# A change to a kernel

A Trainium2 kernel in Tile for eight cores. Each change is traced through the code before it is run; then its result is given, and at the end why.

## The inputs

From the reference program:

~~~python
D_MODEL = 2048
BATCH = 1
SEQ = 256
DEPTH = 1
HEAD_DIM = 64
ATTN_WIDTH = D_MODEL // 2
N_Q_HEADS = ATTN_WIDTH // HEAD_DIM
N_KV_HEADS = N_Q_HEADS // 4
GQA_GROUP = N_Q_HEADS // N_KV_HEADS
N_BRANCH = 3
CMP_LEN = 32
CMP_STRIDE = 16
CMP_OVERLAP = CMP_LEN // CMP_STRIDE
SLC_LEN = 64
SLC_TOPK = 16
WINDOW = 512
Q_BLOCK = 64
CONV_CHANNELS = D_MODEL - ATTN_WIDTH
CONV_TAPS = 31
D_MIX = ATTN_WIDTH + CONV_CHANNELS
D_FF = ((8 * D_MODEL // 3 + 255) // 256) * 256
FFN_CONV_TAPS = 3
N_BUCKETS = 32
MAX_DISTANCE = 128
NORM_EPS = 1e-6
NEG_INF = -1e30
Q_COLS = ATTN_WIDTH
KV_COLS = N_BRANCH * 2 * N_KV_HEADS * HEAD_DIM
GATE_COLS = N_BRANCH * N_Q_HEADS
CONV_IN_COLS = 2 * CONV_CHANNELS
IN_COLS = Q_COLS + KV_COLS + GATE_COLS + CONV_IN_COLS
kernel_name = "hymba_nsa_conformer_convffn"
_drawn_inputs = setup_float32
def setup_float32(seed: int = 0) -> dict:
    key = jax.random.key(0)
    ks = jax.random.split(key, 18)
    f32 = jnp.float32
    nrm = lambda k, shape, s: jax.random.normal(k, shape, f32) * s
    return {
        "x": nrm(ks[0], (BATCH, SEQ, D_MODEL), 1.0),
        "rel_bias": nrm(ks[1], (N_BUCKETS, N_Q_HEADS), 0.5),
        "mix_norm_g": 1.0 + nrm(ks[2], (DEPTH, D_MODEL), 0.02),
        "w_in": nrm(ks[3], (DEPTH, D_MODEL, IN_COLS), D_MODEL ** -0.5),
        "cmp_pos": nrm(ks[4], (DEPTH, 2, CMP_LEN, HEAD_DIM), 0.1),
        "cmp_w1": nrm(ks[5], (DEPTH, 2, CMP_LEN * HEAD_DIM, HEAD_DIM), (CMP_LEN * HEAD_DIM) ** -0.5),
        "cmp_w2": nrm(ks[6], (DEPTH, 2, HEAD_DIM, HEAD_DIM), HEAD_DIM ** -0.5),
        "conv_w": nrm(ks[7], (DEPTH, CONV_TAPS, CONV_CHANNELS), CONV_TAPS ** -0.5),
        "conv_b": nrm(ks[8], (DEPTH, CONV_CHANNELS), 0.01),
        "conv_ln_g": 1.0 + nrm(ks[9], (DEPTH, CONV_CHANNELS), 0.02),
        "conv_ln_b": nrm(ks[10], (DEPTH, CONV_CHANNELS), 0.01),
        "w_out": nrm(ks[11], (DEPTH, D_MIX, D_MODEL), D_MIX ** -0.5),
        "ffn_norm_g": 1.0 + nrm(ks[12], (DEPTH, D_MODEL), 0.02),
        "w_up": nrm(ks[13], (DEPTH, D_MODEL, 2 * D_FF), D_MODEL ** -0.5),
        "ffn_conv_w": nrm(ks[14], (DEPTH, FFN_CONV_TAPS, 2 * D_FF), FFN_CONV_TAPS ** -0.5),
        "ffn_conv_b": nrm(ks[15], (DEPTH, 2 * D_FF), 0.01),
        "w_down": nrm(ks[16], (DEPTH, D_FF, D_MODEL), D_FF ** -0.5),
        "final_norm_g": 1.0 + nrm(ks[17], (D_MODEL,), 0.02),
    }
def setup_float32(seed=0):
    import zlib
    import numpy as np
    out = dict(_drawn_inputs(seed))
    spreads = {}
    factors = {'mix_norm_g': 5.15,
     'conv_b': 19.758,
     'conv_ln_g': 18.777,
     'conv_ln_b': 38.337,
     'ffn_norm_g': 4.195,
     'ffn_conv_b': 21.42,
     'final_norm_g': 22.551,
     'cmp_pos': 3.05}
    for name, (base, spread) in spreads.items():
        noise = np.random.default_rng([zlib.crc32(name.encode()), seed]).standard_normal(out[name].shape)
        drawn = base * np.exp(spread * noise) if base else spread * noise
        out[name] = __import__('jax').numpy.asarray(drawn.astype(out[name].dtype))
    for name, factor in factors.items():
        out[name] = (out[name] * factor).astype(out[name].dtype)
    return out
def setup_inputs():
    return {k: jnp.asarray(v).astype(jnp.bfloat16) for k, v in setup_float32(0).items()}
~~~

## The kernel

This version passes the check below. Parts that the changes do not touch are left out, as marked.

~~~python
import math
import ml_dtypes
import numpy as np
import concourse.bass as bass
import concourse.tile as tile
from concourse import mybir
BF = mybir.dt.bfloat16
F32 = mybir.dt.float32
ALU = mybir.AluOpType
ACT = mybir.ActivationFunctionType
AX = mybir.AxisListType
GROUPS = [list(range(8))]
EPS = 1e-6
NEG = -1e30
D = 2048
KT = 16
QC = 128
KVC = 192
FFH = 704
NB = 32
def input_shard_spec():
    ax = ("core_a", "core_b", "hbm")
    return {
        "rel_bias": (None, ax),
        "conv_w": (None, None, ax),
        "conv_b": (None, ax),
        "conv_ln_g": (None, ax),
        "conv_ln_b": (None, ax),
    }
def _buckets(dist):
    n = np.maximum(dist, 0)
    nf = np.maximum(n, 1).astype(np.float32)
    half = NB // 2
    ratio = np.log(nf / np.float32(half)).astype(np.float32) / np.float32(math.log(128 / half))
    large = np.minimum(half + (ratio * np.float32(NB - half)).astype(np.int32), NB - 1)
    return np.where(n < half, n, large)
def _const_bf16():
    c = np.zeros((128, 640), np.float32)
    c[:, 0:128] = np.eye(128)
    c[:, 128:256] = np.eye(128)[::-1]
    dist = 255 - np.arange(384)
    buck = _buckets(dist)
    for m in range(384):
        if dist[m] >= 0:
            c[buck[m], 256 + m] = 1.0
        else:
            c[32, 256 + m] = 1.0
    return c.astype(ml_dtypes.bfloat16)
def _const_f32():
    c = np.zeros((128, 132), np.float32)
    grp = np.arange(128) // 8
    c[:, 0:128] = (grp[:, None] == grp[None, :]).astype(np.float32) / 2048.0
    c[:, 128] = (np.arange(128) >= 31).astype(np.float32)
    c[:, 129] = EPS * 256.0
    return c
def kernel(tc: tile.TileContext, ins: dict, outs: list) -> None:
    nc = tc.nc
    V, S, G, T, Y = nc.vector, nc.scalar, nc.gpsimd, nc.tensor, nc.sync
    cb_d = nc.inline_tensor(_const_bf16(), name="const_b")
    cf_d = nc.inline_tensor(_const_f32(), name="const_f")
    rscr = nc.dram_tensor("rscr", [2, 384], BF)
    x_d = ins["x"][0]
    win = ins["w_in"][0].rearrange("(k p) n -> p k n", p=128)
    wup_d = ins["w_up"][0].rearrange("(k p) n -> p k n", p=128)
    out_d = outs[0][0]
    E_ = mybir.EngineType
    ORDERED = {E_.PE, E_.DVE, E_.Activation, E_.Pool, E_.SP}
# ... lines 68 to 71 left out
    ):
        def st(name, shape, dt=BF, tag=None, bufs=1):
            if tag:
                return sb.tile(shape, dt, name=name, tag=tag, bufs=bufs)
            return sb.tile(shape, dt, name=name)
        turn = [0]
        def bank(shape, dt=F32, name="bank", at=None):
            if at is None:
                at = (turn[0] + 2) % 8
                turn[0] += 1
            return pp.tile(shape, dt, name=name, tag=f"bank{at}")
        def mm(out, lhsT, rhs, start, stop):
            return T.matmul(out, lhsT=lhsT, rhs=rhs, start=start, stop=stop, skip_group_check=True)
        def gate_on(load, inst):
            tc.add_manual_dep(load.ins, inst.ins.name,
                              mybir.DependencyInfo(mybir.DependencyClass.Sync, mybir.DependencyReason.DATA),
                              reason="leave the DMA engines to the exchange")
        ident = st("ident", [128, 128])
        anti_t = st("anti", [128, 128])
        onehot_t = st("onehot", [33, 384])
        cf = st("cf", [128, 4], F32)
        anti = anti_t[:]
        onehot = onehot_t[:]
        valid0 = cf[:, 0:1]
        kvm = st("kvm", [128, 2, 8, 64])
        kva = st("kva", [128, 2, 8, 64])
        stm = [st(f"stm{t}", [128, 6], F32) for t in range(2)]
        sta = [st(f"sta{t}", [128, 8, 6], F32) for t in range(2)]
        mixA = [st(f"mixA{t}", [128, 128]) for t in range(2)]
        mixB = [st(f"mixB{t}", [128, 128]) for t in range(2)]
        gA = [st(f"gA{t}", [128, 8, 128]) for t in range(2)]
        gB = [st(f"gB{t}", [128, 8, 128]) for t in range(2)]
        h2m = [st(f"h2m_{j}", [128, 2, 128]) for j in range(2)]
# ... lines 105 to 109 left out
        fw = (130, 64, 67)
        fo = [st(f"fo_{j}", [128, w], F32) for j, w in enumerate(fw)]
        fa0 = st("fa_0", [128, 8, 130], F32)
        fa1 = st("fa_1", [128, 8, 131], F32)
        fa = [fa0[:], fa1[:, :, 0:64], fa1[:, :, 64:131]]
        coll = tc.collective(
            replica_groups=GROUPS,
            shared_outs=[kva[:], sta[0][:], sta[1][:], gA[0][:], gA[1][:], gB[0][:], gB[1][:], h2a[:], ssa1[:]]
            + [a[0:64] if i == 5 else a[:] for i, a in enumerate(acta)] + fa,
            sems=22,
        )
        with coll as cc, tc.manual_schedule(engines=ORDERED):
            xt = [st(f"x_{t}", [128, D], tag="xo", bufs=2) for t in range(2)]
            Y.dma_start(out=xt[0][:], in_=x_d[0:128, :])
            Y.dma_start(out=ident[:], in_=cb_d[:, 0:128])
            gmr = st("gmr", [16, 128])
            Y.dma_start(out=gmr[:], in_=ins["mix_norm_g"][0].rearrange("(k p) -> k p", p=128))
            Y.dma_start(out=onehot, in_=cb_d[0:33, 256:640])
            Y.dma_start(out=xt[1][:], in_=x_d[128:256, :])
            pid = Y.partition_id()
            gpid = G.partition_id()
            kind = (pid + 7) // 8 + (pid + 6) // 8 + (pid // 4) * 2 - (pid + 2) // 8 + ((pid + 1) // 8) * 2
            wkv = st("wkv", [128, KT, 256], tag="wo")
            for i in range(4):
                Y.dma_start(out=wkv[:, 4 * i:4 * i + 4, :],
                            in_=win[:, 4 * i:4 * i + 4, bass.ds(kind * 256 + 1024, 256)])
            Y.dma_start(out=anti, in_=cb_d[:, 128:256])
            Y.dma_start(out=cf[:], in_=cf_d[:, 128:132])
            wq = st("wq", [128, KT, QC], tag="wq")
            for i in range(4):
                Y.dma_start(out=wq[:, 4 * i:4 * i + 4, :],
                            in_=win[:, 4 * i:4 * i + 4, bass.ds(pid * QC, QC)])
            wcv = st("wcv", [128, KT, 256], tag="wA")
            wcv_loads = []
            wg = st("wg", [128, KT, 6])
            for i, hh in ((0, 0), (0, 1), (1, 1), (2, 1), (3, 1), (1, 0), (2, 0), (3, 0), (-1, 0)):
                if i < 0:
                    wcv_loads.append(Y.dma_start(out=wg[:], in_=win[:, :, bass.ds(pid * 6 + 2560, 6)]))
                else:
                    wcv_loads.append(
                        Y.dma_start(out=wcv[:, 4 * i:4 * i + 4, 128 * hh:128 * hh + 128],
                                    in_=win[:, 4 * i:4 * i + 4, bass.ds(pid * 128 + (2608 + 1024 * hh), 128)]))
            w1 = st("w1", [128, 32, 128], tag="wB")
            w2k = st("w2k", [128, 128])
            w2v = st("w2v", [128, 64])
            relx = st("relx", [33, 2])
            ssx = st("ssx", [128, 2, 2], F32)
            mh = st("mh", [128, 2], F32)
            qz = st("qz", [128, 2, 256])
            hs = st("hs", [128, 384])
            pc = st("pc", [128, 2, 128])
            up = st("up", [128, 30 + 256])
            sc = st("sc", [128, 2, 2, 15], F32)
            ones = st("ones", [128, 128])
            warm = st("warm", [128, 1], F32)
            V.memset(ones[:], 1.0)
            V.memset(warm[:], 0.0)
            S.activation(out=warm[:], in_=warm[:], func=ACT.Exp)
            V.memset(relx[32:33, :], NEG)
            V.memset(ssx[:], 0.0)
            V.memset(mh[:], -0.5)
            for i in range(2):
                Y.dma_start(out=w1[64 * i:64 * i + 64, :, 64 * i:64 * i + 64],
                            in_=ins["cmp_w1"][0, i].rearrange("(l d) e -> d l e", d=64))
            wo = st("wo", [128, KT, 256], tag="wo")
            wo_d = ins["w_out"][0].rearrange("(k p) n -> p k n", p=128)
            Y.dma_start(out=wo[:, 0:8, :], in_=wo_d[:, 0:8, bass.ds(pid * 256, 256)])
            xres = st("xres", [128, 2, 256])
            gffr = st("gffr", [2, 128])
            Y.dma_start(out=gffr[:], in_=ins["ffn_norm_g"][0, bass.ds(pid * 256, 256)].rearrange("(c p) -> c p", c=2))
            wol = Y.dma_start(out=wo[:, 8:16, :], in_=wo_d[:, 8:16, bass.ds(pid * 256, 256)])
            wpa = st("wpa", [128, KT, 2, 256])
            wpb = st("wpb", [128, KT, 2, 448])
            wup_loads = []
            for k in range(0, KT, 4):
                for hh in (1, 0):
                    wup_loads.append(
                        Y.dma_start(out=wpa[:, k:k + 4, hh, :],
                                    in_=wup_d[:, k:k + 4, bass.ds(pid * FFH + 5632 * hh, 256)]))
            for k in range(0, KT, 2):
                for hh in (1, 0):
                    wup_loads.append(
                        Y.dma_start(out=wpb[:, k:k + 2, hh, :],
                                    in_=wup_d[:, k:k + 2, bass.ds(pid * FFH + 5632 * hh + 256, 448)]))
            gfi = st("gfi", [128, 256])
            Y.dma_start(out=gfi[:], in_=ins["final_norm_g"][bass.ds(pid * 256, 256)].unsqueeze(0).to_broadcast([128, 256]))
            cvr = st("cvr", [34, 128])
            posr = st("posr", [32, 2, 64])
# ... lines 198 to 206 left out
            rsx = st("rsx", [128, 2], F32)
            rsh = st("rsh", [128, 2], F32)
            xj = st("xj", [128, D], tag="xno")
            xj2 = st("xj2", [128, D], tag="xno")
            xT = st("xT", [128, KT, 256], tag="xT")
            H = 960
            bw0 = bank([128, 4, 128])
            b0 = bank([128, 128], BF)
            xb = [[bank([128, 4, 128], BF) for _ in range(4)], [bank([128, 6, 128], BF) for _ in range(3)]]
            def xslot(t, k):
                return xb[0][k // 4][:, k % 4, :] if t == 0 else xb[1][k // 6][:, k % 6, :]
            def xpose(t):
                for k in range(KT):
                    T.transpose(xslot(t, k), xt[t][:, k * 128:(k + 1) * 128], ident[:])
            def evac(t):
                T_ = slice(t * 128, (t + 1) * 128)
                n = (4, 6)[t]
                for k in range(12, 16) if t == 0 else range(6):
                    S.activation(out=xT[:, k, T_], in_=xslot(t, k), func=ACT.Copy, scale=gmT[:, k:k + 1])
                for b in range(3) if t == 0 else (1, 2):
                    k0, k1 = n * b, min(n * b + n, 16)
                    V.tensor_tensor(out=xT[:, k0:k1, T_], in0=xb[t][b][:, 0:k1 - k0, :],
                                    in1=gmT[:, k0:k1].unsqueeze(2).to_broadcast([128, k1 - k0, 128]), op=ALU.mult)
            for _ in range(7):
                mm(bw0[:], ones[:], ones[:].unsqueeze(1).to_broadcast([128, 4, 128]), True, True)
            S.activation(out=xj[:], in_=xt[0][:], func=ACT.Square, accum_out=ssx[:, 0, 0:1])
            T.transpose(b0[:, 0:16], gmr[:], ident[0:16, 0:16])
            V.tensor_copy(gmT[:], b0[:, 0:16])
            ssm = st("ssm", [128, 2], F32)
            def rs_x(t):
                C = slice(t, t + 1)
                if t:
                    V.tensor_tensor(out=ssx[:, 1, 0:1], in0=ssx[:, 1, 0:1], in1=ssx[:, 1, 1:2], op=ALU.add)
                V.tensor_scalar(out=ssm[:, C], in0=ssx[:, t, 0:1], scalar1=1.0 / D, scalar2=EPS, op0=ALU.mult,
                                op1=ALU.add)
                G.tensor_tensor(out=rsx[:, C], in0=ssm[:, C], in1=mh[:, C], op=ALU.pow)
            xpose(0)
# ... lines 244 to 263 left out
            def kv0(k0, k1):
                for k in range(k0, k1):
                    mm(bkv0[:], xT[:, k, 0:128], wkv[:, k, :], k == 0, k == KT - 1)
            def kv1(n0, n1):
                for n in range(n0, n1):
                    k = seq1[n]
                    for e in range(2):
                        mm(bkv1[e][:], xT[:, k, 128:256], wkv[:, k, 128 * e:128 * e + 128], n == 0, n == KT - 1)
# ... lines 272 to 280 left out
            dgr = st("dgr", [128, 2, 2, 128])
            def split_diag(dst, scale):
                for t in range(2):
                    V.tensor_scalar(out=dst[:, 0, t, :], in0=ident[:], scalar1=scale[:, t:t + 1], scalar2=None, op0=ALU.mult)
                    V.scalar_tensor_tensor(out=dst[:, 1, t, :], in0=ident[:], scalar=scale[:, t:t + 1], in1=dst[:, 0, t, :],
                                           op0=ALU.mult, op1=ALU.subtract)
            def rows(dst, src):
                for i in range(2):
                    mm(dst, ones[:], src[:, i].rearrange("p t f -> p (t f)"), i == 0, i == 1)
# ... lines 290 to 299 left out
            def twice(ap, n):
                return ap.rearrange("p (h f) -> p h f", f=64).unsqueeze(2).to_broadcast([128, n, 2, 64])
# ... lines 302 to 310 left out
            inc = cc.remote_dma_broadcast_einops(kva[:], kvm[:], remote_sem=cc.sems[0],
                                                 rearrange="R p t S f -> S p t R f")
            cc.wait_inc(cc.sems[0], inc, acquire=[kva[:]])
            G.memset(w2k[:], 0.0)
            G.memset(w2v[:], 0.0)
            G.memset(up[:, 0:30], 0.0)
            G.tensor_scalar(out=rsh[:], in0=rsx[:], scalar1=0.5, scalar2=None, op0=ALU.mult)
            G.dma_start(out=w2k[0:64, 0:64], in_=ins["cmp_w2"][0, 0])
            G.dma_start(out=w2k[0:64, 64:128], in_=ins["cmp_w2"][0, 0])
            G.dma_start(out=w2v[64:128, :], in_=ins["cmp_w2"][0, 1])
            for hh in range(2):
                G.dma_start(out=fcr[0:3, hh * FFH:(hh + 1) * FFH],
                            in_=ins["ffn_conv_w"][0, :, bass.ds(gpid * FFH + 5632 * hh, FFH)])
                G.dma_start(out=fcr[3:4, hh * FFH:(hh + 1) * FFH],
                            in_=ins["ffn_conv_b"][:, bass.ds(gpid * FFH + 5632 * hh, FFH)])
            dg = st("dg", [128, 32, 128], tag="wC")
            def diag(eng, k0, k1):
                for k in range(k0, k1):
                    src = cvh if k < 31 else cvT
                    if eng is S:
                        S.activation(out=dg[:, k, :], in_=ident[:], func=ACT.Copy, scale=src[:, k:k + 1])
                    else:
                        eng.tensor_scalar(out=dg[:, k, :], in0=ident[:], scalar1=src[:, k:k + 1], scalar2=None,
                                        op0=ALU.mult)
            diag(S, 0, 4)
# ... lines 336 to 338 left out
            for t in range(2):
                G.tensor_copy(xres[:, t, :], xt[t][:, bass.ds(gpid * 256, 256)])
            def conv_mm(hh, k0, k1):
                for k in range(k0, k1):
                    mm(bcv[hh][:], wcv[:, k, hh * 128:(hh + 1) * 128], xT[:, k, :], k == 0, k == KT - 1)
            def value_mm(t, k0, k1):
                for k in range(k0, k1):
                    mm(bval[t][:], wcv[:, k, 0:128], xT[:, k, t * 128:(t + 1) * 128], k == 0, k == KT - 1)
            thg = st("thg", [128, 256])
            gr = st("gr", [128, 256], F32)
# ... lines 349 to 353 left out
            brb = bank([128, 256])
            bk = bank([128, 3, 256], BF)
            bval = [bank([128, 128])]
            bcv = [None, bank([128, 256])]
            for k in range(KT):
                mm(bq[:], wq[:, k, :], xT[:, k, :], k == 0, k == KT - 1)
            rows(brb[:], dgr)
            rb = st("rb", [128, 256], F32)
            S.copy(out=rb[:], in_=brb[:])
            for h in range(2):
                V.scalar_tensor_tensor(out=qz[64 * h:64 * h + 64, h, :], in0=bq[64 * h:64 * h + 64, :], scalar=0.125,
                                       in1=rb[64 * h:64 * h + 64, :], op0=ALU.mult, op1=ALU.mult)
            diag(V, 21, 25)
            bs0 = bank([128, 2, 2, 128])
            bs1 = [bank([128, 2, 256]) for _ in range(2)]
            for h in range(2):
                for i in range(2):
                    mm(bs0[:, h, i, :], anti, rr[:, h, 128:256], h == 0 and i == 0, False)
            for h in range(2):
                for i in range(2):
                    mm(bs1[h][:, i, :], anti, rr[:, h, :], i == 0, False)
            for i in (1, 2, 0):
                for t in range(2):
                    T.transpose(bk[:, i, t * 128:(t + 1) * 128], kva[:, t, 2 * i:2 * i + 2, :].rearrange("p a b -> p (a b)"),
                                ident[:])
            S.copy(out=kT[:], in_=bk[:, 1:3, :])
            S.copy(out=tokT[:], in_=bk[:, 0, :])
            diag(S, 4, 10)
            value_mm(0, 0, 4)
            conv_mm(1, 0, 6)
            misc = bank([128, 512])
            bg = misc[:, 0:12].rearrange("p (t c) -> p t c", t=2)
            bh = misc[:, 16:31]
            bkc = misc[:, 64:256].rearrange("p (a c) -> p a c", a=3)
            bsc = misc[:, 256:320].rearrange("p (t h c) -> p t h c", t=2, h=2)
            for h in range(2):
                mm(bs0[:, h], qz[:, h, 0:128], kT[:, :, 0:128], False, True)
            for h in range(2):
                mm(bs1[h][:], qz[:, h, 128:256], kT[:], False, True)
            conv_mm(1, 6, 16)
            value_mm(0, 4, 12)
            bval.append(bank([128, 128], at=2))
            value_mm(1, 0, 12)
            value_mm(0, 12, 16)
            value_mm(1, 12, 16)
            for t in range(2):
                for k in range(KT):
                    mm(bg[:, t, :], xT[:, k, t * 128:(t + 1) * 128], wg[:, k, :], t == 0 and k == 0, k == KT - 1)
            bcn = [bank([128, 128]) for _ in range(2)]
            def taps(t, k0=0, k1=32):
                for k in range(k0, k1):
                    src = up[:, t * 128 + k:t * 128 + k + 128] if k < 31 else ones[:]
                    mm(bcn[t][:], src, dg[:, k, :], k == 0, k == 31)
            def stats(t):
                i_ = V.bn_stats(out=stm[t][:], in_=bcn[t][:])
                sem = cc.sems[(1, 10)[t]]
                inc = cc.remote_dma_broadcast_einops(sta[t][:], stm[t][:], remote_sem=sem, repeat="R p f -> S p R f")
                cc.wait_inc(sem, inc, acquire=[sta[t][:]])
                return i_
            mv = st("mv", [128, 2, 2], F32)
            rsp = st("rsp", [128, 2], F32)
            rsc = st("rsc", [128, 2], F32)
            z = st("z", [128, 2, 128])
            yh = st("yh", [128, 256], F32)
            ty = st("ty", [128, 256], F32)
            def ln_stats(t):
                V.bn_aggr(out=mv[:, t, :], in_=sta[t][:])
                i_ = V.tensor_scalar(out=rsc[:, t:t + 1], in0=mv[:, t, 1:2], scalar1=EPS, scalar2=None, op0=ALU.add)
                G.tensor_tensor(out=rsp[:, t:t + 1], in0=rsc[:, t:t + 1], in1=mh[:, t:t + 1], op=ALU.pow)
                return i_
            def ln_z(t):
                V.tensor_scalar(out=z[:, t, :], in0=bcn[t][:], scalar1=mv[:, t, 0:1], scalar2=rsp[:, t:t + 1],
                                op0=ALU.subtract, op1=ALU.mult)
            def ln_T(t):
                b = [bank([128, 128], BF, at=a) for a in ((0, 1), (2, 7))[t]]
                for a in b:
                    T.transpose(a[:], z[:, t, :], ident[:])
                return b
            nm = st("nm", [128, 2, 2, 2], F32)
            nmc = st("nmc", [128, 2, 2], F32)
            sm = st("sm", [128, 2, 2, 2], F32)
            smc = st("smc", [128, 2, 2], F32)
            p1 = st("p1", [128, 2, 2, 256])
            p0 = st("p0", [128, 2, 2, 128])
            gate = st("gate", [128, 2, 2, 3], F32)
            V.tensor_reduce(out=nm[:, 0], in_=bs0[:], axis=AX.X, op=ALU.max, negate=True)
            for h in range(2):
                V.tensor_reduce(out=nm[:, 1, h], in_=bs1[h][:], axis=AX.X, op=ALU.max, negate=True)
            def exps(t, h):
                for i in range(2):
                    src = bs1[h][:, i, :] if t else bs0[:, h, i, :]
                    dst = p1[:, h, i, :] if t else p0[:, h, i, :]
                    S.activation(out=dst, in_=src, func=ACT.Exp, bias=nm[:, t, h, i:i + 1],
                                 accum_out=sm[:, t, h, i:i + 1])
            th = st("th", [128, 15], F32)
            gv = gate[:].rearrange("p t h b -> p t (h b)")
            cfs = st("cfs", [128, 2, 2, 2], F32)
            cfc = st("cfc", [128, 2, 2], F32)
            ec = st("ec", [128, 2, 2, 15], F32)
            kcT = st("kcT", [128, 15])
            vc = st("vc", [128, 2, 64])
            def scale_p(t, eng, hs_=(0, 1)):
                if 0 in hs_:
                    V.reciprocal(cfs[:, t], sm[:, t])
                    V.tensor_tensor(out=cfs[:, t], in0=cfs[:, t], in1=gate[:, t, :, 1:3], op=ALU.mult)
                for h in hs_:
                    for i in range(2):
                        dst = p1[:, h, i, :] if t else p0[:, h, i, :]
                        eng.tensor_scalar(out=dst, in0=dst, scalar1=cfs[:, t, h, i:i + 1], scalar2=None, op0=ALU.mult)
            exps(0, 0)
            exps(0, 1)
            TS = (slice(0, 128), slice(128, 256))
            for t in TS:
                V.tensor_tensor(out=gr[:, t], in0=bcv[1][:, t], in1=rb[:, t], op=ALU.mult)
                S.activation(out=thg[:, t], in_=gr[:, t], func=ACT.Tanh, scale=0.5)
            for i in range(2):
                V.tensor_tensor(out=tp[:, i], in0=tokT[:, 16 * i:16 * i + 240].rearrange("p (n l) -> p n l", l=16),
                                in1=posT[:, 16 * i:16 * i + 16].unsqueeze(1).to_broadcast([128, 15, 16]), op=ALU.add)
            diag(V, 29, 32)
            exps(1, 0)
            for t in TS:
                V.tensor_tensor(out=ar[:, t], in0=bval[t.start // 128][:], in1=rb[:, t], op=ALU.mult)
                V.scalar_tensor_tensor(out=up[:, 30 + t.start:30 + t.stop], in0=thg[:, t], scalar=1.0, in1=ar[:, t],
                                       op0=ALU.add, op1=ALU.mult)
            for t in range(2):
                S.activation(out=gv[:, t, :], in_=bg[:, t, :], func=ACT.Tanh, scale=rsh[:, t:t + 1])
            taps(0)
            for l in range(32):
                mm(bh, w1[:, l, :], tp[:, l // 16, :, l % 16], l == 0, l == 31)
            exps(1, 1)
            V.tensor_scalar(out=gv, in0=gv, scalar1=0.5, scalar2=0.5, op0=ALU.mult, op1=ALU.add)
            V.tensor_scalar(out=gate[:, 0, :, 0], in0=gate[:, 0, :, 0], scalar1=valid0, scalar2=None, op0=ALU.mult)
            scale_p(0, V)
            scale_p(1, V, (0,))
            bo = [bank([128, 128]) for _ in range(2)]
            btc = bank([128, 6, 128], BF)
            pt0 = st("pt0", [128, 4, 128])
            pct = st("pct", [128, 2, 128])
            pt1 = [st(f"pt1_{h}", [128, 2, 2, 128]) for h in range(2)]
            for h in range(2):
                for i in range(2):
                    T.transpose(btc[:, 2 * h + i, :], p0[:, h, i, :], ident[:])
            S.activation(out=th[:], in_=bh, func=ACT.Tanh, scale=0.5)
            early = V.scalar_tensor_tensor(out=hs[:].rearrange("p (a b) -> p a b", b=192)[:, :, 0:15],
                                   in0=th[:].unsqueeze(1).to_broadcast([128, 2, 15]), scalar=1.0,
                                   in1=bh.unsqueeze(1).to_broadcast([128, 2, 15]), op0=ALU.add, op1=ALU.mult)
            scale_p(1, V, (1,))
            for ld in wup_loads[0:4]:
                gate_on(ld, early)
            stats(0)
            fcv = fcr[:].rearrange("p (h f) -> p h f", h=2)
            fcl = st("fcl", [4, 128])
            V.tensor_copy(fcl[:].rearrange("p (h f) -> p h f", h=2), fcv[:, :, 640:704])
            mm(bkc[:, 0, 0:15], w2k[:], hs[:, 0:15], True, True)
            for i in range(2):
                mm(bkc[:, 1 + i, :], hs[:, 128 * i:128 * i + 128], w2v[:], False, True)
            S.mul(kcT[:], bkc[:, 0, 0:15], 0.5)
            S.mul(vc[:], bkc[:, 1:3, :], 0.5)
            S.copy(out=pt0[:], in_=btc[:, 0:4, :])
            bp = []
            def p1_T(h):
                b = bank([128, 2, 2, 128], BF)
                for i in range(2):
                    for s in range(2):
                        T.transpose(b[:, i, s, :], p1[:, h, i, s * 128:(s + 1) * 128], ident[:])
                bp.append(b)
                S.copy(out=pt1[h][:], in_=b[:])
            taps(1, 0, 6)
            for h in range(2):
                for t, (o, n) in enumerate(((159, 7), (31, 15))):
                    mm(bsc[:, t, h, 0:n], anti, rr[:, h, o::16], h == 0 and t == 0, False)
                    mm(bsc[:, t, h, 0:n], qz[:, h, t * 128:(t + 1) * 128], kcT[:, 0:n], False, True)
            for t, n in ((0, 7), (1, 15)):
                V.tensor_reduce(out=nmc[:, t, :], in_=bsc[:, t, :, 0:n], axis=AX.X, op=ALU.max, negate=True)
            for t, n in ((0, 7), (1, 15)):
                V.tensor_tensor(out=sc[:, t, :, 0:n], in0=bsc[:, t, :, 0:n],
                                in1=nmc[:, t].unsqueeze(2).to_broadcast([128, 2, n]), op=ALU.add)
            S.activation(out=ec[:], in_=sc[:], func=ACT.Exp)
            p1_T(0)
            p1_T(1)
            ln_stats(0)
            V.tensor_reduce(out=smc[:], in_=ec[:], axis=AX.X, op=ALU.add)
            V.reciprocal(cfc[:], smc[:])
            V.tensor_tensor(out=cfc[:], in0=cfc[:], in1=gate[:, :, :, 0], op=ALU.mult)
            V.tensor_tensor(out=pc[:].rearrange("p t (h n) -> p t h n", n=64)[:, :, :, 0:15], in0=ec[:],
                            in1=cfc[:].unsqueeze(3).to_broadcast([128, 2, 2, 15]), op=ALU.mult)
            taps(1, 6, 27)
            for t in range(2):
                T.transpose(btc[:, 4 + t, :], pc[:, t, :], ident[:])
            taps(1, 27, 32)
            ln_z(0)
            V.tensor_copy(pct[:], btc[:, 4:6, :])
            stats(1)
            bz0 = ln_T(0)
            def ln_out(t, b):
                w = slice(t * 128, (t + 1) * 128)
                S.activation(out=ty[:, w], in_=b[0][:], func=ACT.Tanh, scale=cvh[:, 32:33], bias=cvh[:, 33:34])
                V.tensor_scalar(out=yh[:, w], in0=b[1][:], scalar1=cvh[:, 32:33], scalar2=cvh[:, 33:34],
                                op0=ALU.mult, op1=ALU.add)
                i_ = V.scalar_tensor_tensor(out=mixB[t][:], in0=ty[:, w], scalar=1.0, in1=yh[:, w], op0=ALU.add,
                                       op1=ALU.mult)
                inc = cc.remote_dma_broadcast_einops(gB[t][:], mixB[t][:], remote_sem=cc.sems[3 + t],
                                                     repeat="R p f -> S p R f")
                cc.wait_inc(cc.sems[3 + t], inc, acquire=[gB[t][:]])
                return i_
            def send_mix(dst, src, sem):
                inc = cc.remote_dma_broadcast_einops(dst[:], src[:], remote_sem=sem, repeat="R p f -> S p R f")
                cc.wait_inc(sem, inc, acquire=[dst[:]])
            for h in range(2):
                for i in range(2):
                    mm(bo[0][64 * h:64 * h + 64, :], kva[:, 0, 6 + i, :], pt0[:, 2 * h + i, :], i == 0, False)
                mm(bo[0][64 * h:64 * h + 64, :], vc[:, h, :], pct[:, 0, :], False, True)
            for h in range(2):
                for i in range(2):
                    for s in range(2):
                        mm(bo[1][64 * h:64 * h + 64, :], kva[:, s, 6 + i, :], pt1[h][:, i, s, :], i == 0 and s == 0, False)
                mm(bo[1][64 * h:64 * h + 64, :], vc[:, h, :], pct[:, 1, :], False, True)
            S.copy(out=mixA[0][:], in_=bo[0][:])
            send_mix(gA[0], mixA[0], cc.sems[2])
            bwarm = bank([128, 512], at=5)
            def spin(n):
                for _ in range(n):
                    mm(bwarm[:], ident[:], wo[:, 0:2, :], True, True)
            fT = st("fT", [128, 11, 4], F32)
            bf = bank([128, 11, 4], BF, at=6)
            for i in range(5):
                for hh in range(2):
                    T.transpose(bf[:, 2 * i + hh, :], fcr[:, hh * FFH + i * 128:hh * FFH + i * 128 + 128],
                                ident[0:4, 0:4])
            T.transpose(bf[:, 10, :], fcl[:], ident[0:4, 0:4])
            gfT = st("gfT", [128, 2], F32)
            bmisc = bank([128, 64], BF, at=7)
            T.transpose(bmisc[:, 0:2], gffr[:], ident[0:2, 0:2])
            ln_out(0, bz0)
            spin(3)
            S.copy(out=mixA[1][:], in_=bo[1][:])
            send_mix(gA[1], mixA[1], cc.sems[16])
            gates = ln_stats(1)
            for ld in wup_loads[4:5]:
                gate_on(ld, gates)
            V.tensor_copy(fT[:], bf[:])
            V.tensor_copy(gfT[:], bmisc[:, 0:2])
            ln_z(1)
            bx = [[bank([128, 128], at=3 + 2 * j + c) for c in range(2)] for j in range(2)]
            x1T = st("x1T", [128, 2, 256])
            sq = st("sq", [128, 2, 256])
            def w_out(j, k0, last, cs=(0, 1)):
                for c in cs:
                    C = slice(c * 128, (c + 1) * 128)
                    for r in range(8):
                        rhs = gA[j][:, r, :] if k0 == 0 else gB[j][:, r, :]
                        mm(bx[j][c][:], wo[:, k0 + r, C], rhs, False, last and r == 7)
            for j in range(2):
                for c in range(2):
                    mm(bx[j][c][:], xres[:, j, c * 128:c * 128 + 128], ident[:], True, False)
            w_out(0, 0, False, (0,))
            def send_h0(c):
                if c == 0:
                    i_ = V.tensor_scalar(out=h2m[0][:, 0, :], in0=bx[0][0][:], scalar1=gfT[:, 0:1], scalar2=None,
                                         op0=ALU.mult)
                else:
                    i_ = S.activation(out=h2m[0][:, 1, :], in_=bx[0][1][:], func=ACT.Copy, scale=gfT[:, 1:2])
                sem = cc.sems[(5, 17)[c]]
                inc = cc.remote_dma_broadcast_einops(h2a[:, 0, :, 128 * c:128 * c + 128], h2m[0][:, c, :], remote_sem=sem,
                                                     repeat="R p f -> S p R f")
                cc.wait_inc(sem, inc, acquire=[h2a[:, 0, :, 128 * c:128 * c + 128]])
                return i_
            def send_h(j):
                V.tensor_scalar(out=h2m[j][:, 0, :], in0=bx[j][0][:], scalar1=gfT[:, 0:1], scalar2=None, op0=ALU.mult)
                i_ = S.activation(out=h2m[j][:, 1, :], in_=bx[j][1][:], func=ACT.Copy, scale=gfT[:, 1:2])
                inc = cc.remote_dma_broadcast_einops(h2a[:, j], h2m[j][:].rearrange("p c a -> p (c a)"),
                                                     remote_sem=cc.sems[5 + j], repeat="R p f -> S p R f")
                cc.wait_inc(cc.sems[5 + j], inc, acquire=[h2a[:, j]])
                return i_
            def keep(j):
                J = slice(j * 128, (j + 1) * 128)
                for c in range(2):
                    S.activation(out=sq[:, c, J], in_=bx[j][c][:], func=ACT.Square)
                    V.tensor_copy(x1T[:, c, J], bx[j][c][:])
            ln_out(1, ln_T(1))
            w_out(0, 0, False, (1,))
            w_out(0, 8, True, (0,))
            send_h0(0)
            w_out(0, 8, True, (1,))
            sent0 = send_h0(1)
            for ld in wup_loads[5:7]:
                gate_on(ld, sent0)
            w_out(1, 0, False)
            w_out(1, 8, True)
            keep(0)
# ... lines 644 to 652 left out
            def rms1():
                V.tensor_reduce(out=ms1[:], in_=ssa1[:].rearrange("p r j -> p j r"), axis=AX.X, op=ALU.add)
                G.tensor_tensor(out=rs1[:], in0=ms1[:], in1=mh[:], op=ALU.pow)
                split_diag(dg2, rs1)
                rows(brb2[:], dg2)
                S.mul(rb2[:], brb2[:], float(D) ** 0.5)
            order = [0, 1, 2, 5, 3, 4]
            wmx = st("wmx", [128, KT, 128], tag="wq")
            def wmx_copy(k):
                for hh in range(2):
                    V.tensor_copy(wmx[:, k:k + 4, 64 * hh:64 * hh + 64],
                                  wpb[:, k:k + 4, hh, 384:448])
# ... lines 665 to 678 left out
            uo = {}
            def up_mm(i, hh, k, j=None):
                if i < 2:
                    w = wpa[:, k, hh, i * 128:(i + 1) * 128]
                elif i < 5:
                    w = wpb[:, k, hh, (i - 2) * 128:(i - 1) * 128]
                else:
                    w = wmx[:, k, :]
                o = uo[(i, hh)]
                r = h2v[:, k]
                if j is not None:
                    o, r = o[:, j * 128:(j + 1) * 128], h2v[:, k, j]
                mm(o, w, r, k == 0 and j != 1, k == KT - 1)
            def sums():
                for j in range(2):
                    for c in range(2):
                        mm(bss[:, j:j + 1], sq[:, c, j * 128:(j + 1) * 128], ones[:, 0:1], j == 0 and c == 0, c == 1)
                sent1 = V.tensor_scalar(out=ssm1[:], in0=bss[:], scalar1=EPS * D / 8, scalar2=None, op0=ALU.add)
                inc = cc.remote_dma_broadcast_einops(ssa1[:], ssm1[:], remote_sem=cc.sems[7], repeat="R p f -> S p R f")
                cc.wait_inc(cc.sems[7], inc, acquire=[ssa1[:]])
                for ld in wup_loads[7:]:
                    gate_on(ld, sent1)
# ... lines 701 to 712 left out
            def send_act(i):
                dst = acta[5][0:64] if i == 5 else acta[i][:]
                inc = cc.remote_dma_broadcast_einops(dst, act[i][:], remote_sem=cc.sems[8 + i],
                                                     repeat="R p f -> S p R f")
                cc.wait_inc(cc.sems[8 + i], inc, acquire=[dst])
            steps = []
            for i in order:
# ... lines 720 to 723 left out
            def pieces(n):
                i, hh = steps[n]
                return i, hh, scr[:, n % 4, :], scr[:, 4 + n % 4, :], 10 if i == 5 else 2 * i + hh, sgs[order.index(i) % 2]
            def f_u(n):
                i, hh, u, c, fi, sg = pieces(n)
                if i < 5 and (hh == 0 or i in (1, 2, 4)) and n < nst - 1:
                    S.copy(out=urs[n % 3][:], in_=uo[(i, hh)])
                    G.tensor_tensor(out=u, in0=urs[n % 3][:], in1=rb2[:], op=ALU.mult)
                else:
                    V.tensor_tensor(out=u, in0=uo[(i, hh)], in1=rb2[:], op=ALU.mult)
            def f_i(n):
                i, hh, u, c, fi, sg = pieces(n)
                S.activation(out=c, in_=u, func=ACT.Identity, scale=fT[:, fi, 2:3], bias=fT[:, fi, 3:4])
            def f_t(n):
                i, hh, u, c, fi, sg = pieces(n)
                for q in (1, 2):
                    V.scalar_tensor_tensor(out=c[:, q:], in0=u[:, 0:256 - q], scalar=fT[:, fi, 2 - q:3 - q], in1=c[:, q:],
                                           op0=ALU.mult, op1=ALU.add)
# ... lines 742 to 754 left out
            def stage(n, a, b):
                if n < min(b, 4):
                    f_u(n)
                if a <= n - 1 < b:
                    f_i(n - 1)
                if a <= n - 2:
                    f_t(n - 2)
                    f_p(n - 2)
                if 4 <= n < b:
                    f_u(n)
# ... lines 765 to 771 left out
            KA = 7
# ... lines 773 to 791 left out
            CW = (slice(0, 256), slice(0, 128), slice(128, 256))
            def down(q, i):
                J = slice(0, 128) if q == 0 else slice(128, 256)
                C = CW[q]
                if i == order[0]:
                    for c in range(2) if q == 0 else (q - 1,):
                        o = bd[0][:, c * 128:(c + 1) * 128] if q == 0 else bd[q][:]
                        mm(o, x1T[:, c, J], ident[:], c == 0 or q > 0, False)
                for r in range(8 if i < 5 else 4):
                    mm(bd[q][:], acta[i][:, r if i < 5 else 2 * r, J], wd[i][:, r, C], False, i == order[-1] and r == 7)
            def send_fo(q):
                n = 128 if q == 0 else 64
                a = fo[q][:, 128:129] if q == 0 else fo[2][:, 63 + q:64 + q]
                S.activation(out=junk[:, 0:2 * n], in_=bd[q][:], func=ACT.Square, accum_out=a)
                V.scalar_tensor_tensor(out=fo[q][:, 0:n].bitcast(BF), in0=bd[q][:], scalar=float(D) ** 0.5, in1=gfi[:, CW[q]],
                                       op0=ALU.mult, op1=ALU.mult)
                sem = cc.sems[(14, 15, 18)[q]]
                inc = cc.remote_dma_broadcast_einops(fa[q], fo[q][:], remote_sem=sem, repeat="R p f -> S p R f")
                cc.wait_inc(sem, inc, acquire=[fa[q]])
            def store(j):
                J = slice(j, j + 1)
                src = (fa0, fa1)[j][:, :, 128:130 + j]
                V.tensor_reduce(out=ms2[:, J], in_=src, axis=AX.XY, op=ALU.add)
                G.tensor_tensor(out=rs2[:, J], in0=ms2[:, J], in1=mh[:, J], op=ALU.pow)
                y = st(f"y_{j}", [128, 8, 256], tag="xo", bufs=2)
                for e in range(2):
                    E = slice(4 * e, 4 * e + 4)
                    V.tensor_scalar(out=y[:, E, :], in0=(fa0, fa1)[j][:, E, 0:128].bitcast(BF), scalar1=rs2[:, J],
                                    scalar2=None, op0=ALU.mult)
                    (S if e else Y).dma_start(out=out_d[j * 128:(j + 1) * 128, 1024 * e:1024 * e + 1024],
                                              in_=y[:, E].rearrange("p r f -> p (r f)"))
# ... lines 823 to 834 left out
~~~

## The check

Each version is built for the chip and then run in the instruction-level simulator with its race detector on. The run must end, and the outputs must be finite and agree with the reference within bounds. A version can fail by a data race, a semaphore race, a deadlock, NaN or inf, wrong values, a read of memory that it has not written, or a refusal by the build. The simulator fills memory that was never written with NaN and refuses most reads of bytes that still belong to an earlier tile. Tile gives a tile its slot at its first write; tiles of one tag take their slots in the order in which the code first writes them, while other ready work may be reordered; a deadlock over slots is found when the kernel is built. The race detector takes semaphore waits and drains, with what follows from them, as order. Queue order serves between TensorE's matmuls and transposes, except in the row-tile case below; on another engine it does not order a compute instruction's write after an earlier compute instruction's read, whatever the distance. It also counts as data races, when nothing orders them, two engines on one PSUM bank and 32-partition quadrant, reads included; two matmuls from different row tiles of one tiling mode into one bank and quadrant; and two Pool instructions in which different Q7 cores both read or both write the same 16 partitions, the cores being counted from each operand's start partition. A wait on an engine's compute instruction covers its earlier compute instructions. Most reads of SBUF or PSUM bytes last written under another tensor's name are refused, padding included.

## Change 1, to the kernel above

~~~diff
--- before.py
+++ after.py
@@ -142,10 +142,7 @@
             wcv = st("wcv", [128, KT, 256], tag="wA")
             wcv_loads = []
             wg = st("wg", [128, KT, 6])
-            for i, hh in ((0, 0), (0, 1), (1, 1), (2, 1), (3, 1), (1, 0), (2, 0), (3, 0), (-1, 0)):
-                if i < 0:
-                    wcv_loads.append(Y.dma_start(out=wg[:], in_=win[:, :, bass.ds(pid * 6 + 2560, 6)]))
-                else:
+            for i, hh in ((0, 0), (0, 1), (1, 1), (2, 1), (3, 1), (1, 0), (2, 0), (3, 0)):
                     wcv_loads.append(
                         Y.dma_start(out=wcv[:, 4 * i:4 * i + 4, 128 * hh:128 * hh + 128],
                                     in_=win[:, 4 * i:4 * i + 4, bass.ds(pid * 128 + (2608 + 1024 * hh), 128)]))
@@ -171,6 +168,7 @@
             for i in range(2):
                 Y.dma_start(out=w1[64 * i:64 * i + 64, :, 64 * i:64 * i + 64],
                             in_=ins["cmp_w1"][0, i].rearrange("(l d) e -> d l e", d=64))
+            Y.dma_start(out=wg[:], in_=win[:, :, bass.ds(pid * 6 + 2560, 6)])
             wo = st("wo", [128, KT, 256], tag="wo")
             wo_d = ins["w_out"][0].rearrange("(k p) n -> p k n", p=128)
             Y.dma_start(out=wo[:, 0:8, :], in_=wo_d[:, 0:8, bass.ds(pid * 256, 256)])
@@ -382,7 +380,7 @@
             value_mm(0, 0, 4)
             conv_mm(1, 0, 6)
             misc = bank([128, 512])
-            bg = misc[:, 0:12].rearrange("p (t c) -> p t c", t=2)
+            bg = bank([128, 2, 6], at=4)
             bh = misc[:, 16:31]
             bkc = misc[:, 64:256].rearrange("p (a c) -> p a c", a=3)
             bsc = misc[:, 256:320].rearrange("p (t h c) -> p t h c", t=2, h=2)
@@ -396,9 +394,6 @@
             value_mm(1, 0, 12)
             value_mm(0, 12, 16)
             value_mm(1, 12, 16)
-            for t in range(2):
-                for k in range(KT):
-                    mm(bg[:, t, :], xT[:, k, t * 128:(t + 1) * 128], wg[:, k, :], t == 0 and k == 0, k == KT - 1)
             bcn = [bank([128, 128]) for _ in range(2)]
             def taps(t, k0=0, k1=32):
                 for k in range(k0, k1):
@@ -475,74 +470,86 @@
                 V.tensor_tensor(out=ar[:, t], in0=bval[t.start // 128][:], in1=rb[:, t], op=ALU.mult)
                 V.scalar_tensor_tensor(out=up[:, 30 + t.start:30 + t.stop], in0=thg[:, t], scalar=1.0, in1=ar[:, t],
                                        op0=ALU.add, op1=ALU.mult)
-            for t in range(2):
-                S.activation(out=gv[:, t, :], in_=bg[:, t, :], func=ACT.Tanh, scale=rsh[:, t:t + 1])
-            taps(0)
+            exps(1, 1)
+            taps(0, 0, 27)
             for l in range(32):
                 mm(bh, w1[:, l, :], tp[:, l // 16, :, l % 16], l == 0, l == 31)
-            exps(1, 1)
-            V.tensor_scalar(out=gv, in0=gv, scalar1=0.5, scalar2=0.5, op0=ALU.mult, op1=ALU.add)
-            V.tensor_scalar(out=gate[:, 0, :, 0], in0=gate[:, 0, :, 0], scalar1=valid0, scalar2=None, op0=ALU.mult)
-            scale_p(0, V)
-            scale_p(1, V, (0,))
-            bo = [bank([128, 128]) for _ in range(2)]
-            btc = bank([128, 6, 128], BF)
-            pt0 = st("pt0", [128, 4, 128])
-            pct = st("pct", [128, 2, 128])
-            pt1 = [st(f"pt1_{h}", [128, 2, 2, 128]) for h in range(2)]
-            for h in range(2):
-                for i in range(2):
-                    T.transpose(btc[:, 2 * h + i, :], p0[:, h, i, :], ident[:])
+            taps(0, 27, 32)
             S.activation(out=th[:], in_=bh, func=ACT.Tanh, scale=0.5)
             early = V.scalar_tensor_tensor(out=hs[:].rearrange("p (a b) -> p a b", b=192)[:, :, 0:15],
-                                   in0=th[:].unsqueeze(1).to_broadcast([128, 2, 15]), scalar=1.0,
-                                   in1=bh.unsqueeze(1).to_broadcast([128, 2, 15]), op0=ALU.add, op1=ALU.mult)
-            scale_p(1, V, (1,))
+                                           in0=th[:].unsqueeze(1).to_broadcast([128, 2, 15]), scalar=1.0,
+                                           in1=bh.unsqueeze(1).to_broadcast([128, 2, 15]), op0=ALU.add, op1=ALU.mult)
             for ld in wup_loads[0:4]:
                 gate_on(ld, early)
             stats(0)
             fcv = fcr[:].rearrange("p (h f) -> p h f", h=2)
             fcl = st("fcl", [4, 128])
             V.tensor_copy(fcl[:].rearrange("p (h f) -> p h f", h=2), fcv[:, :, 640:704])
+            V.reciprocal(cfs[:], sm[:])
+            taps(1, 0, 3)
             mm(bkc[:, 0, 0:15], w2k[:], hs[:, 0:15], True, True)
             for i in range(2):
                 mm(bkc[:, 1 + i, :], hs[:, 128 * i:128 * i + 128], w2v[:], False, True)
             S.mul(kcT[:], bkc[:, 0, 0:15], 0.5)
             S.mul(vc[:], bkc[:, 1:3, :], 0.5)
-            S.copy(out=pt0[:], in_=btc[:, 0:4, :])
-            bp = []
-            def p1_T(h):
-                b = bank([128, 2, 2, 128], BF)
-                for i in range(2):
-                    for s in range(2):
-                        T.transpose(b[:, i, s, :], p1[:, h, i, s * 128:(s + 1) * 128], ident[:])
-                bp.append(b)
-                S.copy(out=pt1[h][:], in_=b[:])
-            taps(1, 0, 6)
+            for t in range(2):
+                for k in range(KT):
+                    mm(bg[:, t, :], xT[:, k, t * 128:(t + 1) * 128], wg[:, k, :], t == 0 and k == 0, k == KT - 1)
+            for t in range(2):
+                S.activation(out=gv[:, t, :], in_=bg[:, t, :], func=ACT.Tanh, scale=rsh[:, t:t + 1])
             for h in range(2):
                 for t, (o, n) in enumerate(((159, 7), (31, 15))):
                     mm(bsc[:, t, h, 0:n], anti, rr[:, h, o::16], h == 0 and t == 0, False)
                     mm(bsc[:, t, h, 0:n], qz[:, h, t * 128:(t + 1) * 128], kcT[:, 0:n], False, True)
+            V.tensor_scalar(out=gv, in0=gv, scalar1=0.5, scalar2=0.5, op0=ALU.mult, op1=ALU.add)
+            V.tensor_scalar(out=gate[:, 0, :, 0], in0=gate[:, 0, :, 0], scalar1=valid0, scalar2=None, op0=ALU.mult)
+            V.tensor_tensor(out=cfs[:], in0=cfs[:], in1=gate[:, :, :, 1:3], op=ALU.mult)
             for t, n in ((0, 7), (1, 15)):
                 V.tensor_reduce(out=nmc[:, t, :], in_=bsc[:, t, :, 0:n], axis=AX.X, op=ALU.max, negate=True)
             for t, n in ((0, 7), (1, 15)):
                 V.tensor_tensor(out=sc[:, t, :, 0:n], in0=bsc[:, t, :, 0:n],
                                 in1=nmc[:, t].unsqueeze(2).to_broadcast([128, 2, n]), op=ALU.add)
             S.activation(out=ec[:], in_=sc[:], func=ACT.Exp)
-            p1_T(0)
-            p1_T(1)
-            ln_stats(0)
+            for h in range(2):
+                for i in range(2):
+                    S.activation(out=p0[:, h, i, :], in_=p0[:, h, i, :], func=ACT.Copy, scale=cfs[:, 0, h, i:i + 1])
+            def scale_p1(h):
+                for i in range(2):
+                    V.tensor_scalar(out=p1[:, h, i, :], in0=p1[:, h, i, :], scalar1=cfs[:, 1, h, i:i + 1], scalar2=None,
+                                    op0=ALU.mult)
+            scale_p1(0)
             V.tensor_reduce(out=smc[:], in_=ec[:], axis=AX.X, op=ALU.add)
             V.reciprocal(cfc[:], smc[:])
             V.tensor_tensor(out=cfc[:], in0=cfc[:], in1=gate[:, :, :, 0], op=ALU.mult)
             V.tensor_tensor(out=pc[:].rearrange("p t (h n) -> p t h n", n=64)[:, :, :, 0:15], in0=ec[:],
                             in1=cfc[:].unsqueeze(3).to_broadcast([128, 2, 2, 15]), op=ALU.mult)
-            taps(1, 6, 27)
+            scale_p1(1)
+            bo = [bank([128, 128]) for _ in range(2)]
+            btc = bank([128, 6, 128], BF)
+            pt0 = st("pt0", [128, 4, 128])
+            pct = st("pct", [128, 2, 128])
+            pt1 = [st(f"pt1_{h}", [128, 2, 2, 128]) for h in range(2)]
+            bp = []
+            def p1_T(h):
+                b = bank([128, 2, 2, 128], BF)
+                for i in range(2):
+                    for s in range(2):
+                        T.transpose(b[:, i, s, :], p1[:, h, i, s * 128:(s + 1) * 128], ident[:])
+                bp.append(b)
+            taps(1, 3, 23)
+            p1_T(0)
+            for h in range(2):
+                for i in range(2):
+                    T.transpose(btc[:, 2 * h + i, :], p0[:, h, i, :], ident[:])
             for t in range(2):
                 T.transpose(btc[:, 4 + t, :], pc[:, t, :], ident[:])
-            taps(1, 27, 32)
+            S.copy(out=pt0[:], in_=btc[:, 0:4, :])
+            V.tensor_copy(pct[:], btc[:, 4:6, :])
+            S.copy(out=pt1[0][:], in_=bp[0][:])
+            p1_T(1)
+            taps(1, 23, 32)
+            ln_stats(0)
             ln_z(0)
-            V.tensor_copy(pct[:], btc[:, 4:6, :])
             stats(1)
             bz0 = ln_T(0)
             def ln_out(t, b):
@@ -563,13 +570,14 @@
                 for i in range(2):
                     mm(bo[0][64 * h:64 * h + 64, :], kva[:, 0, 6 + i, :], pt0[:, 2 * h + i, :], i == 0, False)
                 mm(bo[0][64 * h:64 * h + 64, :], vc[:, h, :], pct[:, 0, :], False, True)
+            S.copy(out=mixA[0][:], in_=bo[0][:])
+            send_mix(gA[0], mixA[0], cc.sems[2])
+            S.copy(out=pt1[1][:], in_=bp[1][:])
             for h in range(2):
                 for i in range(2):
                     for s in range(2):
                         mm(bo[1][64 * h:64 * h + 64, :], kva[:, s, 6 + i, :], pt1[h][:, i, s, :], i == 0 and s == 0, False)
                 mm(bo[1][64 * h:64 * h + 64, :], vc[:, h, :], pct[:, 1, :], False, True)
-            S.copy(out=mixA[0][:], in_=bo[0][:])
-            send_mix(gA[0], mixA[0], cc.sems[2])
             bwarm = bank([128, 512], at=5)
             def spin(n):
                 for _ in range(n):
~~~

### Trace

1. Hunks in order.
 - `wg` load leaves the `wcv_loads` loop, so that list shrinks from 9 to 8.
 - The `wg` load returns on the SP queue after the two `w1` loads and before `wo`.
 - `bg` stops being `misc[:, 0:12]` and becomes a PSUM tile [128, 2, 6] with tag bank4; `turn` does not advance.
 - The 32 gate matmuls move from after `value_mm(1, 12, 16)` to after `vc`.
 - `taps(0)` splits into 27 + 5 around the `bh` chain; `exps(1, 1)` moves up.
 - `scale_p` calls give way to one `cfs` over both t, ScalarE scaling of `p0`, and `scale_p1` on VectorE.
 - `bo`, `btc`, `pt0`, `pct`, `pt1` and `p1_T` move down; `taps(1)` splits 3/20/9; `ln_stats(0)` moves after it.
 - The `pt1` copies leave `p1_T`; the second goes after `mixA[0]`'s copy.

2. Is `wg` loaded before its first read? The load precedes `wo` and all gated `wup_loads` on the SP queue, so no gate stands before it that depends on the gate matmuls. `wg` has a tile of its own, and the matmul `mm(bg[:, t, :], ..., wg[:, k, :], ...)` reads it under that name. Tile derives the wait. The uses of `wcv_loads`, if any, are in left-out lines; no guess is made about them.

3. Which banks rotate where? `bw0` takes turn 0, bank 2; `xb` ends at turn 8, bank 2. Further allocations are left out, so let `brb` be bank a. Then `bk` a+1, `bval[0]` a+2, `bcv[1]` a+3, `bs0` a+4, `bs1` a+5 and a+6, `misc` a+7, `bcn` a and a+1, `bo` a+2 and a+3, `btc` a+4, `p1_T` a+5 and a+6. The relative order of rotating calls after the change is the same.

4. The fixed numbers limit a, since the version before passes.
 - a=0 puts `bval[1]` (bank 2) on `bval[0]`, whose last matmuls follow: cycle.
 - a=4 puts it on `bs1[1]`, whose `exps(1, 1)` stood behind the gate tanh: cycle.
 - a=5, 6 and 7 put `bf`, `bmisc` or `ln_T(0)` on `bcn[1]`, with a VectorE reader ahead of `ln_z(1)`: cycle.
 - That leaves 1, 2 or 3.
 With a=1, `bwarm`, `bf` and `bmisc` at 5, 6, 7 are exactly the banks of `btc`, `bp[0]`, `bp[1]`, all released by then, and `bval[1]` at 2 lies on `bcn[1]`, which needs the second half anyway. With a=2, `spin` would wait behind `bo[1]`; with a=3, `misc` would wait behind `bval[1]`. The printed placements fit a=1 best, though they do not prove it.

5. Bank 4 with a=1 holds `bcv[1]`, then `bg`, then `bo[1]`. `bcv[1]` was last read by the `gr` products, well before. `bg` is read by `S.activation(out=gv[:, t, :], in_=bg[:, t, :], ...)`, and `bo[1]` is first written after `pt1[1]`. First writes follow that order, and no reader of `bg` waits for `bo[1]`. No slot cycle there.

6. Does the late `pt1[1]` copy hold a bank someone needs? On ScalarE it stands after `S.copy(out=mixA[0][:], in_=bo[0][:])`, which needs `bo[0]` matmuls, which stand after `ln_T(0)` on TensorE. `ln_T(0)` takes banks 0 and 1. With a=1, `bp[1]` is bank 7, bank 0 is `misc` (last read by the `sc` adds) and bank 1 is `bcn[0]` (last read by `ln_z(0)`). So nothing closes a ring. With a=2 or 3, `bp[1]` would be bank 0 or 1 and the ring would close. This is the point on which the version hangs.

7. Accumulation bits. `bg`: t=0, k=0 starts and clears bank 4; t=1, k=0 has no start and overwrites six clear columns; k=15 ends. The Trainium skill's PSUM page says a first matmul clears the bits of the whole bank on the quadrants it writes, and a later one without the flag overwrites where the bit is clear. `misc`: `bh` starts at l=0; `bkc[:, 0, 0:15]` starts and the two halves follow on clear columns 128 to 255; `bsc` starts at h=0, t=0, and its three other blocks find clear bits before their second matmul adds. Data already in `bkc` stays through the clear. `taps(0, 0, 27)` leaves `bcn[0]` open over `bh`, but they sit in banks 1 and 0. `taps(1)` stays open in bank 2 while `bg` (4), `bsc` (0), `btc` (5) and `p1_T` (6, 7) are written. No sum is cut.

8. Values. `sm` is [128, t, h, i]; all eight columns are filled by `exps` for t=0 and t=1 before `V.reciprocal(cfs[:], sm[:])`. `gate[:, :, :, 1:3]` has shape [128, 2, 2, 2] and is halved and shifted first. `p0` scaling on ScalarE is an in-place Copy with fp32 `cfs[:, 0, h, i:i + 1]`, the same product as before; `scale_p1` takes index 1. `gate[:, 0, :, 0]` gets `valid0` before `cfc` reads it. The transposes of `p0`, `p1` and `pc` all follow their scaling.

9. Queues against each other. TensorE: `bg`, `bsc`, taps 3 to 22, `p1_T(0)`, `btc`, `p1_T(1)`, taps 23 to 31, `ln_T(0)`, `bo[0]`. ScalarE: `th`, `kcT`, `vc`, gate tanh, `ec`, `p0`, `pt0`, `pt1[0]`, `mixA[0]`, `pt1[1]`. VectorE: `early`, `stats(0)`, `cfs`, `nmc`, `sc`, `scale_p1(0)`, `pc`, `scale_p1(1)`, `pct`, `ln_z(0)`, `stats(1)`. First trip: `gv` waits for `bg`, issued before `bsc`. Middle: `ec` waits for `sc`, which waits for `bsc`, which waits for `kcT`, earlier than the tanh. Last: `bo[1]` waits for `pt1[1]`, which waits for `bo[0]` only. `ln_z(0)` waits for the exchange of `stats(0)`, sent by every core earlier in its own order. No ring.

10. Semaphores keep their sends: 1, 10, 2, 3, 16 as before, and `acquire` names the same buffers. The sends keep their relative order. Two engines on one bank: `misc` reads by ScalarE and VectorE against `bsc` writes are within one tile, which Tile serializes by bank.

11. Weighing: values, bits and semaphores close. The riskiest new access is `S.copy(out=pt1[1][:], in_=bp[1][:])` behind `mixA[0]`; `at=a) for a in ((0, 1), (2, 7))[t]` closes it provided `bp[1]` sits in bank 7, which the placements favour. A pass is forecast, with a slot deadlock as the main alternative.

Verdict before the run: it passes the check (chance of passing: 80 in 100).

### Result

The version passed the check.

## Why change 1 passed

A near version read memory that it had not written, or went out of bounds:

~~~text
concourse.bass_interp.WorkerFailure: Worker process crashed during simulation: 3 (exit code 1), 4 (exit code 1), 5 (exit code 1), 6 (exit code 1), 8 (exit code 1)
Worker 3 raised RuntimeError: Attempt to read data for sbuf tensor pt1_1_750 (id: 119) accessed memory that's uninitialized
(The other workers' errors are in this exception's `raised`, and on stderr.)
~~~

From that version to this one:

~~~diff
--- before.py
+++ after.py
@@ -571,4 +571,7 @@
                     mm(bo[0][64 * h:64 * h + 64, :], kva[:, 0, 6 + i, :], pt0[:, 2 * h + i, :], i == 0, False)
                 mm(bo[0][64 * h:64 * h + 64, :], vc[:, h, :], pct[:, 0, :], False, True)
+            S.copy(out=mixA[0][:], in_=bo[0][:])
+            send_mix(gA[0], mixA[0], cc.sems[2])
+            S.copy(out=pt1[1][:], in_=bp[1][:])
             for h in range(2):
                 for i in range(2):
@@ -576,7 +579,4 @@
                         mm(bo[1][64 * h:64 * h + 64, :], kva[:, s, 6 + i, :], pt1[h][:, i, s, :], i == 0 and s == 0, False)
                 mm(bo[1][64 * h:64 * h + 64, :], vc[:, h, :], pct[:, 1, :], False, True)
-            S.copy(out=mixA[0][:], in_=bo[0][:])
-            S.copy(out=pt1[1][:], in_=bp[1][:])
-            send_mix(gA[0], mixA[0], cc.sems[2])
             bwarm = bank([128, 512], at=5)
             def spin(n):
~~~

The delicate place is `pt1[1]`. The change takes the copy out of `p1_T`, so `T.transpose` fills only `bp[1]`. `S.copy(out=pt1[1][:], in_=bp[1][:])` now stands alone, after `send_mix(gA[0], mixA[0], cc.sems[2])` and before the loop that issues `mm(bo[1][64 * h:64 * h + 64, :], ..., pt1[h][:, i, s, :], ...)`. The loop's h=1 trips read `pt1[1]`, so the read follows its write in the code and Tile derives the wait.

The near version had the same copy below that loop. Its h=1 matmuls then came first, with no earlier write to depend on. Its message names `pt1_1_750`, the tile `pt1_1`, as uninitialized. The lines that differ are the three moved above the loop; among them only the copy writes `pt1[1]`.

The deciding rule comes from the check's text and the message: never-written memory holds NaN and a matmul's read of it is refused. In straight code, Tile derives a read's wait for a write only if the code issues that write before it.

The late copy also keeps `bp[1]` occupied until after `mixA[0]`. With `brb` in bank 1, `bp[1]` is in bank 7, which `ln_T(0)` in banks 0 and 1 does not need; that placement is inferred from partly unprinted allocations.

On a chip. No chip run of this version is shown, and a pass in the simulator leaves that open.

The trace in hindsight. The forecast was right. Step 9 comes nearest: "`bo[1]` waits for `pt1[1]`", but no step asks whether the copy precedes its reading loop.

Step 5, "`bo[1]` is first written after `pt1[1]`", holds for the order of the code only: the h=0 matmuls write `bo[1]` first and read only `pt1[0]`; data does not hold them for `pt1[1]`.

Step 9, "which waits for `bo[0]` only": the copy also reads `bp[1]`, written by `p1_T(1)`.

Step 11 closes the copy by bank 7; the line that closes the read is the copy's place above the loop.

Steps 3 to 7 rest on an inferred starting bank, allocations being left out. The pass settles against the ring step 6 finds for a=2 or 3. Step 2's unseen users of `wcv_loads` did no harm.

To carry over. When a PSUM evacuation copy is split from its transposes and moved later, check that it still stands in the code before the first matmul that reads its destination, as well as whether its bank is freed in time.
